# A change to a kernel

A Trainium2 kernel in Tile for eight cores. Each change is traced through the code before it is run; then its result is given, and at the end why.

## The inputs

From the reference program:

~~~python
D_MODEL = 2048
BATCH = 1
SEQ = 256
DEPTH = 2
RMS_EPS = 1e-6
GLA_WIDTH = D_MODEL // 2
GLA_HEADS = 4
GLA_KEY_WIDTH = GLA_WIDTH // 2
GLA_DK = GLA_KEY_WIDTH // GLA_HEADS
GLA_DV = GLA_WIDTH // GLA_HEADS
GLA_GATE_RANK = 16
GLA_GATE_TAU = 16.0
GLA_CHUNK = 64
GLA_SPLITS = (GLA_KEY_WIDTH, GLA_KEY_WIDTH, GLA_WIDTH, GLA_WIDTH, GLA_GATE_RANK)
GLA_COLS = sum(GLA_SPLITS)
RWKV_WIDTH = D_MODEL - GLA_WIDTH
RWKV_HEAD = 64
RWKV_HEADS = RWKV_WIDTH // RWKV_HEAD
RWKV_DECAY_LORA = max(32, int(round(1.8 * RWKV_WIDTH ** 0.5 / 32)) * 32)
RWKV_AAA_LORA = max(32, int(round(1.8 * RWKV_WIDTH ** 0.5 / 32)) * 32)
RWKV_GATE_LORA = max(32, int(round(0.6 * RWKV_WIDTH ** 0.8 / 32)) * 32)
RWKV_SPLITS = (RWKV_WIDTH, RWKV_WIDTH, RWKV_WIDTH, RWKV_DECAY_LORA, RWKV_AAA_LORA, RWKV_GATE_LORA)
RWKV_COLS = sum(RWKV_SPLITS)
RWKV_LN_EPS = RWKV_HEAD * 1e-5
MIX_IN_COLS = GLA_COLS + RWKV_COLS
MOBA_HEADS = 16
MOBA_HD = D_MODEL // MOBA_HEADS
MOBA_BLOCK = 256
~~~

The reference program's inputs, by name, type and shape, before any split over the cores:

~~~text
x: bfloat16 [1, 256, 2048]
norm_mix: bfloat16 [2, 2048]
norm_ffn: bfloat16 [2, 2048]
norm_final: bfloat16 [2048]
mix_in_w: bfloat16 [1, 2048, 6448]
gla_gate_w2: bfloat16 [1, 16, 512]
gla_gate_b: bfloat16 [1, 512]
gla_norm: bfloat16 [1, 256]
rwkv_mu: bfloat16 [1, 3360]
rwkv_w0: bfloat16 [1, 1024]
rwkv_w2: bfloat16 [1, 64, 1024]
rwkv_a0: bfloat16 [1, 1024]
rwkv_a2: bfloat16 [1, 64, 1024]
rwkv_g2: bfloat16 [1, 160, 1024]
rwkv_k_k: bfloat16 [1, 1024]
rwkv_k_a: bfloat16 [1, 1024]
rwkv_r_k: bfloat16 [1, 16, 64]
rwkv_ln_w: bfloat16 [1, 1024]
rwkv_ln_b: bfloat16 [1, 1024]
mix_out_w: bfloat16 [1, 2048, 2048]
attn_qkv_w: bfloat16 [1, 2048, 6144]
attn_out_w: bfloat16 [1, 2048, 2048]
ffn_gate_w: bfloat16 [2, 2048, 5632]
ffn_up_w: bfloat16 [2, 2048, 5632]
ffn_down_w: bfloat16 [2, 5632, 2048]
~~~

## The kernel

This version passes the check below. Parts that the changes do not touch are left out, as marked.

~~~python
import math
import numpy as np
from concourse import mybir
import concourse.bass as bass
AX = ("core_a", "core_b", "hbm")
BF = mybir.dt.bfloat16
F32 = mybir.dt.float32
U16 = mybir.dt.uint16
I32 = mybir.dt.int32
ACT = mybir.ActivationFunctionType
OP = mybir.AluOpType
XY = mybir.AxisListType
PE = mybir.EngineType.PE
ORD = {PE, mybir.EngineType.DVE, mybir.EngineType.Activation}
G8 = [list(range(8))]
KAPPA = -0.6065306597126334
K2 = 0.5 * KAPPA
SYNC = mybir.DependencyInfo(mybir.DependencyClass.Sync, mybir.DependencyReason.DATA)
NOSYNC = mybir.DependencyInfo(mybir.DependencyClass.NoSync, mybir.DependencyReason.DATA)
def input_shard_spec():
    col = (None, None, AX)
    return {
        "mix_in_w": col, "mix_out_w": col, "attn_out_w": col,
        "ffn_gate_w": col, "ffn_up_w": col, "ffn_down_w": (None, AX, None),
        "norm_ffn": (None, AX), "norm_final": (AX,),
        "rwkv_w0": (None, AX), "rwkv_a0": (None, AX), "rwkv_k_k": (None, AX), "rwkv_k_a": (None, AX),
        "rwkv_ln_w": (None, AX), "rwkv_ln_b": (None, AX), "rwkv_r_k": (None, AX, None),
        "rwkv_w2": col, "rwkv_a2": col, "rwkv_g2": col,
        "gla_gate_w2": (None, None, ("core_a", "core_b")), "gla_gate_b": (None, ("core_a", "core_b")),
        "gla_norm": (None, "hbm"),
    }
EARLY = ("dl", "twa", "sqk", "th", "km", "rn", "kn", "am", "E2", "fk", "sg")
MERGE = ("n2", "d20", "d21", "d30", "d31", "dl00", "dl01", "dl10", "dl11", "X00", "X01", "X10", "X11")
def const_tables():
# ... lines 35 to 39 left out
    def blk(b):
        return (i[:, None] // b == i[None, :] // b).astype(np.float32)
# ... lines 42 to 50 left out
    D = (s - (t + 128)).astype(np.float32)
    M = np.where(D <= 0, 0.0, -1e30).astype(np.float32)
# ... lines 53 to 59 left out
def kernel(tc, ins, outs):
# ... lines 61 to 67 left out
    pid = nc.partition_id()
    V, S, T, GP = nc.vector, nc.scalar, nc.tensor, nc.gpsimd
    dma = nc.sync.dma_start
    NCB = cb_np.shape[1]
    with tc.sbuf_pool(name="wp", bufs=1) as wp, tc.sbuf_pool(name="sb", bufs=1) as sb, \
# ... lines 73 to 76 left out
        def ov(h, region, shape, dt, name):
            n = int(np.prod(shape[1:])) * (4 if dt == F32 else 2)
            o = bump.get((h, region), 6688 if region == "m" else 0)
            bump[(h, region)] = o + (n + 31) // 32 * 32
            return (mx0, mx1)[h].tile(shape, dt, name=name, offset=o)
        later_tiles = {}
        def lt(h, shape, dt, name):
            if (h, name) not in later_tiles:
                later_tiles[(h, name)] = ov(h, "l", shape, dt, f"{name}_l{h}")
            return later_tiles[(h, name)]
        def pt(name, bank):
            return psp.tile([128, 512], F32, name=name, tag=f"{bank}_{half[0]}")
        def ptb(name, bank):
            return psp.tile([128, 8, 128], BF, name=name, tag=f"{bank}_{half[0]}")
        def mm(out, lhsT, rhs, start=True, stop=True):
            return T.matmul(out, lhsT, rhs, start=start, stop=stop)
        def rsqrt_mean(y, ss, n, eps, nm):
            t = sb.tile([128, 2], F32, name="nt_" + nm)
            V.tensor_scalar(t[:, 0:1], ss, 0.5 / n, 0.5 * eps, OP.mult, OP.add)
            V.tensor_scalar(y.bitcast(I32), t[:, 0:1].bitcast(I32), -0.5, 1597463007.0 - 2.0 ** 22, OP.mult, OP.add)
            for _ in range(2):
                V.scalar_tensor_tensor(t[:, 1:2], y, t[:, 0:1], y, OP.mult, OP.mult)
                V.scalar_tensor_tensor(y, t[:, 1:2], 1.5, y, OP.subtract, OP.mult)
        g2 = nc.gpsimd.dma_start
        idt = sb.tile([128, 128], BF, name="idt")
        pr0 = sb.tile([16, 128], BF, name="pr0")
        x_sb = [sb.tile([128, 2048], BF, name=f"x_sb{h}", tag=f"t1{h}") for h in range(2)]
        wm = wp.tile([128, 16, 806], BF, name="wm", tag="w_a")
        def ld_wm(a, b):
            dma(out=wm[:, a:b, :], in_=ins["mix_in_w"][0, a * 128:b * 128, :].rearrange("(k p) c -> p k c", p=128))
        q2 = nc.scalar.dma_start
        pr = sb.tile([12, 128], BF, name="pr")
# ... lines 109 to 119 left out
        ident = idt[:]
        lw2 = sb.tile([128, 5, 128], BF, name="lw2")
# ... lines 122 to 128 left out
        cb = sb.tile([128, NCB], BF, name="cb")
# ... lines 130 to 132 left out
        pr2 = sb.tile([6, 128], BF, name="pr2")
        dma(out=pr2[0:2, :], in_=ins["norm_mix"][1, bass.ds(pid * 256, 256)].rearrange("(k p) -> k p", p=128))
        dma(out=pr2[2:6, :], in_=ins["norm_ffn"][:, :].rearrange("l (k p) -> (l k) p", p=128))
        fb = sb.tile([128, 640], BF, name="fb")
# ... lines 137 to 140 left out
        def wdma(out, in_, gate=None):
            i = dma(out=out, in_=in_)
            if gate:
                tc.add_manual_dep(i.ins, pins[gate].ins.name, SYNC, reason="gate")
            n = 3 if len(flight) < 20 else 2
            if len(flight) >= 3:
                tc.add_manual_dep(i.ins, flight[-n].ins.name, SYNC, reason="throttle")
            elif flight_gate:
                tc.add_manual_dep(i.ins, flight_gate[0].ins.name, SYNC, reason="gate")
            flight.append(i)
        flight_gate = []
        wmo = wp.tile([128, 16, 256], BF, name="wmo", tag="w_o")
        wg, wu, wd = [None, None], [None, None], [None, None]
        def load_mo():
            for c in range(4):
                wdma(wmo[:, 4 * c:4 * c + 4, :], ins["mix_out_w"][0, c * 512:(c + 1) * 512, :].rearrange("(k p) c -> p k c", p=128))
        def load_gu(l):
            wg[l] = [wp.tile([128, 2, 704], BF, name=f"wg{l}{c}", tag=f"w_g{c}") for c in range(8)]
            wu[l] = [wp.tile([128, 2, 704], BF, name=f"wu{l}{c}", tag=f"w_u{c}") for c in range(8)]
            for c in range(8):
                wdma(wg[l][c][:], ins["ffn_gate_w"][l, c * 256:(c + 1) * 256, :].rearrange("(k p) c -> p k c", p=128))
                wdma(wu[l][c][:], ins["ffn_up_w"][l, c * 256:(c + 1) * 256, :].rearrange("(k p) c -> p k c", p=128))
        def load_dn(l):
            wd[l] = wp.tile([128, 6, 2048], BF, name=f"wd{l}", tag="w_a")
            for k in range(5):
                wdma(wd[l][:, k, :], ins["ffn_down_w"][l, k * 128:(k + 1) * 128, :], (("qk1", "ff00")[1 - l]) if k == 0 else None)
            wdma(wd[l][0:64, 5, :], ins["ffn_down_w"][l, 640:704, :])
        half[0] = 0
        S.preload_act_table_set("exp_and_others")
        p0 = ptb("p0", "b")
        T.transpose(p0[:, 0, 0:16], pr0[:, :], ident[0:16, 0:16])
        pb0 = sb.tile([128, 16], BF, name="pb0")
        V.tensor_copy(pb0[:], p0[:, 0, 0:16])
        hres = [sb.tile([128, 2, 128], F32, name=f"hres{h}") for h in range(2)]
        Pgb = wp.tile([128, 2, 8, 806], BF, name="Pgb", tag="w_p")
        Pg = [Pgb[:, h, :, :] for h in range(2)]
        xgb = sb.tile([128, 2, 16, 128], BF, name="xgb", tag="t2")
        pps, sss, pk_ = {}, {}, {}
        def x_tr(h, c):
            half[0] = h
            p = ptb(f"xt{h}{c}", f"c{c}")
            for k in range(8):
                T.transpose(p[:, k, :], x_sb[h][:, (8 * c + k) * 128:(8 * c + k + 1) * 128], ident)
            for a in (0, 4):
                k = 8 * c + a
                V.tensor_tensor(xgb[:, h, k:k + 4, :], p[:, a:a + 4, :], pb0[:, k:k + 4].unsqueeze(2).to_broadcast([128, 4, 128]), OP.mult)
        def x_ss(h):
            ss = sss[h] = sb.tile([128, 2], F32, name=f"ssx{h}")
            sq = (mx0, mx1)[h].tile([128, 2048], BF, name=f"sqx{h}", offset=2048)
            S.activation(sq[:], x_sb[h][:], ACT.Square, accum_out=ss[:, 0:1])
            rsqrt_mean(ss[:, 1:2], ss[:, 0:1], 2048, 1e-6, f"x{h}")
            half[0] = h
            pps[h] = [pt(f"pp{h}{j}", "bg"[j]) for j in range(2)]
        def proj_k(h, k):
            for j in range(2):
                i = mm(pps[h][j][:, 0:403], xgb[:, h, k, :], wm[:, k, j * 403:(j + 1) * 403], k == 0, k == 15)
                if j == 0:
                    pk_[h, k] = i
        def proj_send(h):
            ss, pp = sss[h], pps[h]
            po = (mx0, mx1)[h].tile([128, 806], BF, name=f"po{h}", offset=6144)
            S.activation(po[:, 0:403], pp[0][:, 0:403], ACT.Copy, scale=ss[:, 1:2])
            i = V.tensor_scalar(po[:, 403:806], pp[1][:, 0:403], ss[:, 1:2], None, OP.mult)
            if h == 0:
                flight_gate.append(i)
            with tc.collective(replica_groups=G8, shared_outs=[Pg[h]], sems=1, stream=f"s{h}") as cc:
                i = cc.remote_dma_broadcast_einops(Pg[h], po[:], remote_sem=cc.sems[0], repeat="R p f -> S p R f")
                cc.wait_inc(cc.sems[0], i, acquire=[Pg[h]])
        def own_x(h):
            half[0] = h
            p = ptb(f"xr{h}", "g")
            for c in range(2):
                T.transpose(p[:, c, :], x_sb[h][:, bass.ds(pid * 256 + c * 128, 128)], ident)
            S.copy(hres[h][:], p[:, 0:2, :])
            if h == 0:
                T.transpose(p[:, 2, 0:6], pr2[:, :], ident[0:6, 0:6])
                V.tensor_copy(pf[:, 0:5], p[:, 2, 0:5])
                V.tensor_copy(pf[:, 17:18], p[:, 2, 5:6])
        x_ss(0)
        x_ss(1)
        with tc.manual_schedule(engines={PE}):
# ... lines 222 to 232 left out
            for k in range(2):
                proj_k(1, k)
            T.transpose(psw[:, 0, 0:12], pr[:, :], ident[0:12, 0:12])
            for k in range(2, 16):
                proj_k(1, k)
# ... lines 238 to 241 left out
        pf = sb.tile([128, 28], F32, name="pf")
        V.tensor_copy(pf[:, 5:17], psw[:, 0, 0:12])
        V.tensor_scalar(pf[:, 18:20], pf[:, 11:13], 0.5, None, OP.mult)
        V.tensor_scalar(pf[:, 20:21], pf[:, 14:15], 0.5, None, OP.mult)
        V.tensor_scalar(pf[:, 21:22], pf[:, 14:15], -0.5, 1.0, OP.mult, OP.add)
        V.memset(pf[:, 22:23], 10.0 * math.log(2.0))
        V.memset(pf[:, 23:24], -K2)
        V.memset(pf[:, 24:25], K2)
        V.memset(pf[:, 25:26], -0.5)
        V.memset(pf[:, 26:27], 0.5)
        V.memset(pf[:, 27:28], 64e-5)
        gc16 = sb.tile([128, 2], F32, name="gc16")
        V.memset(gc16[:, 0:1], -1.0 / 16)
        V.memset(gc16[:, 1:2], 1.0 / 16)
        rkb = sb.tile([128, 2], BF, name="rkb")
        V.tensor_scalar(rkb[:], cb[:, C_HM:C_HM + 2], pf[:, 15:16], None, OP.mult)
        ones_t = sb.tile([128, 128], F32, name="ones_t")
        V.memset(ones_t[:], 1.0)
        ones_f = ones_t[:]
        m4 = cb[:, C_M4:C_M4 + 512].bitcast(U16)
        m8 = cb[:, C_B8:C_B8 + 128].bitcast(U16)
        minc = cb[:, C_M4 + 128:C_M4 + 256].bitcast(U16)
        one_b = cb[:, C_ONE:C_ONE + 1]
        stA = {}
        trw = [sb.tile([128, 6, 132], BF, name=f"trw{h}") for h in range(2)]
        V.memset(trw[0][:, :, 0:1], 0.0)
        attm_ = [sb.tile([128, 128], BF, name=f"attm{h}") for h in range(2)]
        sc4_ = [[sb.tile([128, 4, 128], BF, name=f"sc4{h}{j}") for j in range(2)] for h in range(2)]
        nd1_ = [sb.tile([128, 2, 128], BF, name=f"nd1{h}") for h in range(2)]
        CS_ = [sb.tile([128, 129], F32, name=f"CS{h}") for h in range(2)]
        for h in range(2):
# ... lines 273 to 276 left out
            V.memset(CS_[h][:, 0:1], 0.0)
        lns, tanhs, pins, later, steps = {}, {}, {}, [], {}
        def mixer(h, oT):
            half[0] = h
            P = Pg[h].rearrange("p r f -> p (r f)")
            merge = {}
            attm, sc4, nd1, CS = attm_[h], sc4_[h], nd1_[h], CS_[h]
            def w(shape, dt, nm):
                reg = "e" if nm in EARLY else "t" if nm in MERGE else "m"
                if reg == "t" and nm in merge:
                    return merge[nm]
                merge[nm] = ov(h, reg, shape, dt, f"{nm}_{h}")
                return merge[nm]
            def after(pin, i):
                if h == 1:
                    tc.add_manual_dep(i.ins, pins[pin].ins.name, NOSYNC, reason="order")
            def before(k, i):
                if h == 0:
                    tc.add_manual_dep(pk_[1, k].ins, i.ins.name, NOSYNC, reason="order")
            def slot(key, i):
                if h == 1:
                    tc.add_manual_dep(steps[key].ins, i.ins.name, NOSYNC, reason="order")
                return i
            def tanh(out, in_, **kw):
                i = S.activation(out, in_, ACT.Tanh, **kw)
                if h == 1:
                    tc.add_manual_dep(pins["lnset"].ins, i.ins.name, NOSYNC, reason="act table")
                tanhs.setdefault(h, []).append(i)
                return i
            def ln(out, in_, **kw):
                i = S.activation(out, in_, ACT.Ln, **kw)
                tc.add_manual_dep(i.ins, pins["lnset"].ins.name, NOSYNC, reason="act table")
                lns.setdefault(h, []).append(i)
            hd = pid // 2
            pr_ = ptb(f"prw{h}", "b")
            i = T.transpose(pr_[:, 3, :], P[:, 6160:6288], ident)
            if h == 1:
                tc.add_manual_dep(i.ins, pins["sc0"].ins.name, NOSYNC, reason="order")
            T.transpose(pr_[:, 4, :], P[:, 6288:6416], ident)
            T.transpose(pr_[:, 5, :], P[:, 6320:6448], ident)
            for j in range(3):
                before(7, T.transpose(pr_[:, j, :], P[:, bass.ds(pid * 128 + 3088 + 1024 * j, 128)], ident))
            tr = trw[h]
            if h == 1:
                V.tensor_copy(tr[:, :, 0:1], trw[0][:, :, 128:129])
            slot(("d3", 1), V.tensor_copy(tr[:, 3:6, 1:129], pr_[:, 3:6, :]))
            slot(("d3", 0), S.copy(tr[:, 0:3, 1:129], pr_[:, 0:3, :]))
            pg = ptb(f"pgla{h}", "g")
            T.transpose(pg[0:16, 2, :], P[:, 3072:3088], ident)
            T.transpose(pg[:, 0, :], P[:, bass.ds(hd * 128, 128)], ident)
            before(8, T.transpose(pg[:, 1, :], P[:, bass.ds(hd * 128 + 512, 128)], ident))
            lr = w([128, 6, 128], BF, "lr")
            dl = w([128, 6, 128], BF, "dl")
            twa = w([128, 128], BF, "twa")
            th = w([128, 2, 128], F32, "th")
            sqk = w([128, 128], BF, "sqk")
            km = w([128, 2], F32, "km")
            rn = w([128, 128], F32, "rn")
            kn = w([128, 128], F32, "kn")
            am = w([128, 128], F32, "am")
            sg = w([128, 2, 128], F32, "sg")
            sgb = w([128, 2, 128], BF, "sgb")
            E1 = w([128, 129], F32, "E1")
            E2 = w([128, 128], F32, "E2")
            fk = w([128, 128], F32, "fk")
            gq = w([128, 128], F32, "gq")
            gl = w([16, 128], BF, "gl")
            qk_ = w([128, 2, 128], BF, "qkT")
            az = w([128, 128], F32, "az")
            la = w([128, 128], F32, "la")
            rk = w([128, 2, 128], BF, "rk")
            bt = w([128, 128], BF, "bt")
            kt = w([128, 128], BF, "kt")
            pwa = pt(f"pwa{h}", "c0")
            pk = pt(f"pk{h}", "c1")
            pz = pt(f"pz{h}", "g")
            og = P[:, bass.ds(pid * 128 + 2048, 128)]
            def shift(j):
                return V.scalar_tensor_tensor(lr[:, j, :], dl[:, j, :], pf[:, 5 + j:6 + j], tr[:, j, 1:129], OP.mult, OP.add)
            with tc.manual_schedule(engines={mybir.EngineType.DVE, mybir.EngineType.Activation} if h == 0 else {mybir.EngineType.SP}):
                V.tensor_tensor(dl[:, 3:6, :], tr[:, 3:6, 0:128], tr[:, 3:6, 1:129], OP.subtract)
                slot(("X", 0, 1), shift(3))
                slot(("D", 0, 0), tanh(twa[:], lr[:, 3, :]))
                before(9, mm(pwa[:, 128:256], lw2[:, 1, :], lr[:, 3, :]))
                i = mm(pwa[:, 0:128], lw2[:, 0, :], twa[:])
                before(10, i)
                slot(("px", 1, 0), i)
                V.tensor_tensor(dl[:, 0:3, :], tr[:, 0:3, 0:128], tr[:, 0:3, 1:129], OP.subtract)
                slot(("D", 0, 1), shift(1))
                GP.tensor_scalar(lr[:, 0, :], dl[:, 0, :], pf[:, 5:6], None, OP.mult)
                GP.tensor_tensor(lr[:, 0, :], lr[:, 0, :], tr[:, 0, 1:129], OP.add)
                slot(("X", 1, 0), tanh(th[:, 0, :], pwa[:, 0:128], scale=0.5, bias=pf[:, 18:19]))
                S.activation(sqk[:], lr[:, 1, :], ACT.Square, scale=pf[:, 13:14])
                i = mm(pk[:, 0:128], cb[:, C_B64:C_B64 + 128], sqk[:])
                before(12, i)
                slot(("px", 2, 0), i)
                slot(("D", 1, 0), tanh(th[:, 1, :], pwa[:, 128:256], scale=0.5, bias=pf[:, 19:20]))
                V.tensor_copy(gl[:], pg[0:16, 2, :])
                mm(pz[:, 0:128], lw2[0:16, 4, :], gl[:])
                V.tensor_tensor_scan(CS[:, 1:129], ones_f, th[:, 0, :], 0.0, OP.add, OP.add)
                slot(("X", 1, 1), V.tensor_scalar(km[:], pf[:, 23:25], CS[:, 64:65], None, OP.mult))
                V.tensor_scalar(kn[:], pk[:, 0:128], 1e-24, 0.5, OP.max, OP.mult)
                V.tensor_scalar(rn[:].bitcast(I32), kn[:].bitcast(I32), -0.5, 1597463007.0 - 2.0 ** 22, OP.mult, OP.add)
                S.activation(E1[:], CS[:], ACT.Exp, scale=K2, bias=km[:, 0:1])
                S.activation(fk[:], th[:, 1, :], ACT.Identity, scale=pf[:, 20:21], bias=pf[:, 21:22])
                S.activation(E2[:], CS[:, 1:129], ACT.Exp, scale=-K2, bias=km[:, 1:2])
                fill = [lambda: shift(4), lambda: shift(5),
                        lambda: V.tensor_tensor(rk[:, 1, :], lr[:, 0, :], E1[:, 1:129], OP.mult),
                        lambda: V.tensor_tensor(fk[:], fk[:], lr[:, 1, :], OP.mult),
                        lambda: V.tensor_tensor(kt[:], fk[:], E2[:], OP.mult)]
                for n_ in range(2):
                    V.tensor_tensor(am[:], rn[:], rn[:], OP.mult)
                    fill.pop(0)()
                    V.tensor_tensor(am[:], am[:], kn[:], OP.mult)
                    fill.pop(0)()
                    V.scalar_tensor_tensor(rn[:], am[:], 1.5, rn[:], OP.subtract, OP.mult)
                    if n_ == 0:
                        fill.pop(0)()
                        slot(("X", 2, 0), tanh(sg[:], lr[:, 4:6, :], scale=0.5))
                        tanh(gq[:], og, scale=0.5)
                S.activation(am[:], th[:, 1, :], ACT.Identity, scale=-0.5, bias=pf[:, 25:26])
                V.scalar_tensor_tensor(kn[:], lr[:, 1, :], pf[:, 13:14], rn[:], OP.mult, OP.mult)
                V.tensor_tensor(rk[:, 0, :], kn[:], E1[:, 0:128], OP.mult)
                V.tensor_tensor(am[:], am[:], kn[:], OP.mult)
                V.tensor_tensor(bt[:], am[:], E2[:], OP.mult)
                S.copy(qk_[:], pg[:, 0:2, :])
            S.activation(az[:], pz[:, 0:128], ACT.Abs, bias=pf[:, 16:17])
            S.activation(az[:], az[:], ACT.Exp, scale=-1.0)
            V.tensor_scalar(la[:], pz[:, 0:128], pf[:, 16:17], 0.0, OP.add, OP.min)
            if h == 0:
                pins["lnset"] = S.preload_act_table_set("natural_log_exp_and_others")
                for t_ in tanhs[h]:
                    tc.add_manual_dep(pins["lnset"].ins, t_.ins.name, NOSYNC, reason="act table")
            ln(az[:], az[:], bias=1.0)
            rkk = w([128, 128], BF, "rkk")
            psc = [pt(f"psc{h}{j}", f"c{j}") for j in range(2)]
            for j in range(2):
                q = slice(64 * j, 64 * j + 64)
                mm(psc[j][:, 256:512], bt[q, :], rk[q, :, :])
            for j in range(2):
                V.copy_predicated(nd1[:, j, :], m8, psc[j][:, 256:384])
            for j in range(2):
                q = slice(64 * j, 64 * j + 64)
                pins[f"sc{h}"] = mm(psc[j][:, 0:256], kt[q, :], rk[q, :, :])
            m_ = pf[:, 7:8]
            i = GP.tensor_scalar(lr[:, 2, :], dl[:, 2, :], m_, None, OP.mult)
            if h == 0:
                tc.add_manual_dep(i.ins, pins["sc0"].ins.name, NOSYNC, reason="order")
            GP.tensor_tensor(lr[:, 2, :], lr[:, 2, :], tr[:, 2, 1:129], OP.add)
            i = GP.tensor_tensor(rkk[:], lr[:, 0, :], fk[:], OP.mult)
            if h == 0:
                tc.add_manual_dep(i.ins, pins["sc0"].ins.name, NOSYNC, reason="order")
            pn = ptb(f"pn{h}", "b")
            for j in range(2):
                T.transpose(pn[:, j, :], nd1[:, j, :], ident)
            nd0 = w([128, 2, 128], BF, "nd0")
            S.copy(nd0[:], pn[:, 0:2, :])
            p1 = w([128, 2, 2, 128], BF, "p1")
            V.tensor_tensor(p1[:, :, 1, :], nd1[:], ident.unsqueeze(1).to_broadcast([128, 2, 128]), OP.add)
            V.tensor_tensor(p1[:, :, 0, :], nd0[:], ident.unsqueeze(1).to_broadcast([128, 2, 128]), OP.add)
            S.activation(sgb[:], sg[:], ACT.Identity, scale=0.5, bias=pf[:, 26:27])
            for j in range(2):
                V.copy_predicated(sc4[j][:].rearrange("p a t -> p (a t)"), m4, psc[j][:])
            lv = w([128, 2, 4, 128], BF, "lv")
            for j in range(2):
                i = GP.tensor_tensor(lv[:, j, :, :], sc4[j][:, 2, :].unsqueeze(1).to_broadcast([128, 4, 128]),
                                 cb[:, C_LEV:C_LEV + 512].rearrange("p (l t) -> p l t", l=4), OP.mult)
                after("op0", i)
            def evac(j, dst, src, key=None):
                if h == 0 and j == 1:
                    i = V.tensor_copy(dst, src)
                else:
                    i = S.copy(dst, src)
                if h == 0 and key:
                    steps[key] = i
            pa = pt(f"pa{h}", "b")
            pav = pa[:].rearrange("p (j a t) -> p j a t", j=2, a=2)
            for j in range(2):
                mm(pav[:, j, 0, :], nd1[:, j, :], nd0[:, j, :])
                mm(pav[:, j, 1, :], nd0[:, j, :], nd1[:, j, :])
            n2 = w([128, 2, 2, 128], BF, "n2")
            S.copy(n2[:], pav[:])
            def grow(name, j, d, parts, extra=None):
                p = pt(name, f"c{j}")
                v = p[:, 0:384].rearrange("p (a t) -> p a t", a=3)
                with tc.manual_schedule(engines={PE}):
                    mm(v[:, 0:2, :], ident, d, True, False)
                    for a_ in range(2):
                        mm(v[:, a_, :], parts[a_][0], parts[a_][1], False, a_ == 1)
                    if extra:
                        mm(v[:, 2, :], extra[0], extra[1])
                return v
            ds = []
            for j in range(2):
                v = grow(f"pb{h}{j}", j, p1[:, j], ((n2[:, j, 1, :], p1[:, j, 0, :]), (p1[:, j, 0, :], n2[:, j, 1, :])),
                         (n2[:, j, 0, :], n2[:, j, 1, :]))
                d = w([128, 3, 128], BF, f"d2{j}")
                evac(j, d[:], v)
                ds.append(d)
            for j in range(2):
                d = ds[j]
                v = grow(f"pd{h}{j}", j, d[:, 0:2, :], ((d[:, 2, :], d[:, 0, :]), (d[:, 0, :], d[:, 2, :])))
                dn = w([128, 2, 128], BF, f"d3{j}")
                evac(j, dn[:], v[:, 0:2, :], ("d3", j))
                ds[j] = dn
            own_x(h)
            pv = ptb(f"pv{h}", "g")
            T.transpose(pv[:, 0, :], lr[:, 2, :], ident)
            if h == 0:
                T.transpose(pv[:, 1, :], kt[:], ident)
                T.transpose(pv[:, 2, :], bt[:], ident)
            nv = 3 if h == 0 else 1
            vt = w([128, 3, 128], BF, f"vt{h}")
            S.copy(vt[:, 0:nv, :], pv[:, 0:nv, :])
            def solve_rhs():
                s0 = None
                if h == 1:
                    s0 = w([128, 128], BF, "s0")
                    em = w([128, 1], F32, "em")
                    S.activation(em[:], CS[:, 64:65], ACT.Exp, scale=K2)
                    V.tensor_scalar(s0[:], stA["rw"][:], em[:], None, OP.mult)
                prh = pt(f"prh{h}", "g")
                with tc.manual_schedule(engines={PE}):
                    if h == 1:
                        mm(prh[:, 0:128], rk[:, 0, :], s0[:], True, False)
                    for j in range(2):
                        v_ = slice(64 * j, 64 * j + 64)
                        mm(prh[:, v_], sc4[j][:, 0, :], vt[:, 0, v_], h == 0, h == 0 or j == 1)
                rhs = w([128, 128], BF, "rhs")
                S.copy(rhs[:], prh[:, 0:128])
                return s0, rhs
            if h == 0:
# ... lines 509 to 513 left out
            bon = w([128, 130], F32, "bon")
            S.copy(bon[:], pG[:, 0:130])
            BB = w([128, 128], F32, "BB")
            LG = w([128, 128], F32, "LG")
            for j in range(2):
                v_ = slice(64 * j, 64 * j + 64)
                V.scalar_tensor_tensor(BB[:, v_], vt[:, 0, v_], bon[:, 128 + j:129 + j], fb[:, 128 + 64 * j:192 + 64 * j], OP.mult, OP.add)
            after("op0", GP.tensor_tensor(BB[:], BB[:], bon[:, 0:128], OP.mult))
            after("op0", GP.tensor_tensor(LG[:], fb[:, 0:128], bon[:, 0:128], OP.mult))
            for l in range(4):
                for j in range(2):
                    d = ds[j]
                    px = pt(f"px{h}{l}{j}", f"c{j}")
                    i = mm(px[:, 0:128], lv[:, j, l, :], d[:, 0, :])
                    if h == 0:
                        steps["px", l, j] = i
                    if h == 1 and l == 0:
                        tc.add_manual_dep(i.ins, pins["op0"].ins.name, NOSYNC, reason="order")
                    if h == 1 and l == 1:
                        later.append(i)
                    X = w([128, 128], BF, f"X{l % 2}{j}")
                    evac(j, X[:], px[:, 0:128], ("X", l, j))
                    dn = w([128, 2, 128], BF, f"dl{l % 2}{j}")
                    if l < 3:
                        v = grow(f"py{h}{l}{j}", j, d[:, 0:2, :], ((d[:, 1, :], X[:]), (X[:], d[:, 1, :])))
                        evac(j, dn[:], v[:, 0:2, :], ("D", l, j))
                    else:
                        py = pt(f"py{h}{l}{j}", f"c{j}")
                        with tc.manual_schedule(engines={PE}):
                            mm(py[:, 0:128], ident, d[:, 1, :], True, False)
                            mm(py[:, 0:128], X[:], d[:, 1, :], False, True)
                        evac(j, dn[:, 1, :], py[:, 0:128])
                    ds[j] = dn
            if h == 1:
                s0, rhs = solve_rhs()
            pu = pt(f"pu{h}", "b")
            for j in range(2):
                v_ = slice(64 * j, 64 * j + 64)
                mm(pu[:, v_], ds[j][:, 1, :], rhs[:, v_])
            U = w([128, 128], BF, "U")
            S.copy(U[:], pu[:, 0:128])
            pY = pt(f"pY{h}", "c0")
            with tc.manual_schedule(engines={PE}):
                if h == 1:
                    mm(pY[:, 0:128], rk[:, 1, :], s0[:], True, False)
                    for j in range(2):
                        v_ = slice(64 * j, 64 * j + 64)
                        mm(pY[:, v_], sc4[j][:, 1, :], vt[:, 0, v_], False, False)
                    for j in range(2):
                        v_ = slice(64 * j, 64 * j + 64)
                        mm(pY[:, v_], sc4[j][:, 3, :], U[:, v_], False, j == 1)
                else:
                    for j in range(2):
                        v_ = slice(64 * j, 64 * j + 64)
                        mm(pY[:, v_], sc4[j][:, 1, :], vt[:, 0, v_], True, False)
                        mm(pY[:, v_], sc4[j][:, 3, :], U[:, v_], False, True)
            st = w([128, 2, 6], F32, "st")
            mv = w([128, 2, 2], F32, "mv")
# ... lines 572 to 577 left out
            for j in range(2):
                V.bn_aggr(mv[:, j, :], st[:, j, :])
            for j in range(2):
                v_ = slice(64 * j, 64 * j + 64)
                V.scalar_tensor_tensor(yn[:, v_], pY[:, v_], mv[:, j, 0:1], LG[:, v_], OP.subtract, OP.mult)
            rv = w([128, 2, 2], F32, "rv")
            V.tensor_scalar(rv[:, 0, :], mv[:, :, 1], 0.5, 32e-5, OP.mult, OP.add)
            V.tensor_scalar(rs[:].bitcast(I32), rv[:, 0, :].bitcast(I32), -0.5, 1597463007.0 - 2.0 ** 22, OP.mult, OP.add)
            for n_ in range(2):
                V.tensor_tensor(rv[:, 1, :], rs[:], rs[:], OP.mult)
                V.tensor_tensor(rv[:, 1, :], rv[:, 1, :], rv[:, 0, :], OP.mult)
                V.scalar_tensor_tensor(rs[:], rv[:, 1, :], 1.5, rs[:], OP.subtract, OP.mult)
            for j in range(2):
                v_ = slice(64 * j, 64 * j + 64)
                lasty = V.scalar_tensor_tensor(oc[:, 1, v_], yn[:, v_], rs[:, j:j + 1], BB[:, v_], OP.mult, OP.add)
            if h == 0:
                pS = pt("pS", "c1")
                with tc.manual_schedule(engines={PE}):
                    mm(pS[:, 0:128], vt[:, 1, :], vt[:, 0, :], True, False)
                    mm(pS[:, 0:128], vt[:, 2, :], U[:], False, True)
                srw = sb.tile([128, 128], F32, name="srw")
                V.scalar_tensor_tensor(srw[:], pS[:, 0:128], E1[:, 128:129], cb[:, C_B64:C_B64 + 128], OP.mult, OP.mult)
                stA["rw"] = srw
            GP.tensor_scalar(gq[:], gq[:], 0.5, 0.5, OP.mult, OP.add)
            GP.tensor_tensor(gq[:], gq[:], og, OP.mult)
            GP.tensor_tensor(gq[:], gq[:], fb[:, 256:384], OP.mult)
            V.tensor_tensor(la[:], la[:], az[:], OP.subtract)
            gc = w([128, 128], F32, "gc")
            V.tensor_tensor_scan(gc[:], ones_f, la[:], 0.0, OP.mult, OP.add)
            gm = w([128, 2], F32, "gm")
            V.tensor_scalar(gm[:], gc16[:], gc[:, 63:64], None, OP.mult)
            gE = w([128, 2, 128], F32, "gE")
            S.activation(gE[:, 0, :], gc[:], ACT.Exp, scale=1.0 / 16, bias=gm[:, 0:1])
            S.activation(gE[:, 1, :], gc[:], ACT.Exp, scale=-1.0 / 16, bias=gm[:, 1:2])
            qt = w([128, 128], BF, "qt")
            ktl = w([128, 128], BF, "ktl")
            V.scalar_tensor_tensor(qt[:], qk_[:, 0, :], 128 ** -0.5, gE[:, 0, :], OP.mult, OP.mult)
            V.tensor_tensor(ktl[:], qk_[:, 1, :], gE[:, 1, :], OP.mult)
            pat = pt(f"pat{h}", "g")
            after("op0", mm(pat[:, 0:128], ktl[:], qt[:]))
            V.copy_predicated(attm[:], minc, pat[:, 0:128])
            Vo = P[:, bass.ds(pid * 128 + 1024, 128)]
            Vx = P[:, bass.ds(hd * 512 - pid * 128 + 1152, 128)]
            if h == 1:
                gs0 = w([128, 256], BF, "gs0")
                gem = w([128, 1], F32, "gem")
                S.activation(gem[:], gc[:, 63:64], ACT.Exp, scale=1.0 / 16)
                V.tensor_scalar(gs0[:], stA["gl"][:], gem[:], None, OP.mult)
            po_ = pt(f"pog{h}", "g")
# ... lines 627 to 634 left out
            S.activation(osq[:], po_[:, 0:256], ACT.Square, accum_out=sso[:, 0:1])
            V.tensor_tensor(osb[:], po_[:, 0:128], gq[:], OP.mult)
            rsqrt_mean(sso[:, 1:2], sso[:, 0:1], 256, 1e-6, f"g{h}")
            V.tensor_scalar(oc[:, 0, :], osb[:], sso[:, 1:2], None, OP.mult)
            if h == 0:
                pkt = ptb("pkt", "g")
                T.transpose(pkt[:, 0, :], ktl[:], ident)
                ktm = w([128, 128], BF, "ktm")
                S.copy(ktm[:], pkt[:, 0, :])
                pSg = pt("pSg", "g")
                with tc.manual_schedule(engines={PE}):
                    mm(pSg[:, 128:256], ktm[:], Vx)
                    mm(pSg[:, 0:128], ktm[:], Vo)
                sgl = sb.tile([128, 256], F32, name="sgl")
# ... lines 649 to 651 left out
            for c in range(2):
                i = T.transpose(pot[:, c, :], oc[:, c, :], ident)
                tc.add_manual_dep(i.ins, lasty.ins.name, NOSYNC, reason="order")
            pins[f"oT{h}"] = S.copy(oT[:], pot[:, 0:2, :])
        bias = sb.tile([128, 2, 256], F32, name="bias")
        def make_bias():
            cf = lt(0, [128, 512], F32, "cf")
            slo = sb.tile([128, 2], F32, name="slo")
            g2(out=cf[:], in_=cf_d[:, 0:512])
            g2(out=slo[:], in_=sl_d[bass.ds(pid, 1), :].to_broadcast([128, 2]))
            g2(out=fb[:, 384:640], in_=ins["norm_final"][:].unsqueeze(0).to_broadcast([128, 256]))
            for j in range(2):
                i = V.scalar_tensor_tensor(bias[:, j, :], cf[:, 0:256], slo[:, j:j + 1], cf[:, 256:512], OP.mult, OP.add)
                tc.add_manual_dep(i.ins, pins["ff00"].ins.name, NOSYNC, reason="order")
        def gather(h, dst, src):
            with tc.collective(replica_groups=G8, shared_outs=[dst], sems=1, stream=f"s{h}") as cc:
                i = cc.remote_dma_broadcast_einops(dst, src, remote_sem=cc.sems[0], repeat="R p f -> S p R f")
                cc.wait_inc(cc.sems[0], i, acquire=[dst])
        def a2a(h, dst, src):
            with tc.collective(replica_groups=G8, shared_outs=[dst], sems=1, stream=f"s{h}") as cc:
                i = cc.remote_dma_broadcast_einops(dst, src, remote_sem=cc.sems[0], rearrange="R p S f -> S p R f")
                cc.wait_inc(cc.sems[0], i, acquire=[dst])
        oTt = [sb.tile([128, 2, 128], BF, name=f"oT{h}") for h in range(2)]
        oAllb = sb.tile([128, 2, 8, 256], BF, name="oAllb", tag="t2")
        oAll = [oAllb[:, h, :, :] for h in range(2)]
        pay = [sb.tile([128, 258], BF, name=f"pay{h}") for h in range(2)]
        hAll = [lt(h, [128, 8, 258], BF, "hAll") for h in range(2)]
        zrt = [sb.tile([128, 8, 256], BF, name=f"zr{h}", tag=f"t1{h}") for h in range(2)]
# ... lines 680 to 682 left out
        def hi_lo(h, ss):
            V.tensor_copy(pay[h][:, 256:257], ss)
            V.tensor_tensor(pay[h][:, 257:258], ss, pay[h][:, 256:257], OP.subtract)
        def gcols(stage):
            return ((2, 3), (0, 1), (4, 17))[stage]
        phs = {}
        def sqs(h, stage):
            half[0] = h
            sqh = lt(h, [128, 256], BF, "sqh")
            g = gcols(stage)
            S.activation(sqh[:].rearrange("p (c t) -> p c t", c=2), hres[h][:], ACT.Square)
            for c in range(2):
                V.tensor_scalar(pay[h][:, c * 128:(c + 1) * 128], hres[h][:, c, :], pf[:, g[c]:g[c] + 1], None, OP.mult)
        def pss(h):
            half[0] = h
            sqh = lt(h, [128, 256], BF, "sqh")
            p = pt(f"pss{h}", "b")
            for c in range(2):
                mm(p[:, 0:1], sqh[:, c * 128:(c + 1) * 128], one_b, c == 0, c == 1)
            hi_lo(h, p[:, 0:1])
            gather(h, hAll[h][:], pay[h][:])
        def og(h):
            gather(h, oAll[h], oTt[h][:].rearrange("p c t -> p (c t)"))
        def op(h, wo, mixer_order):
            half[0] = h
            ps_ = [pt(f"pop{h}{c}", f"c{c}") for c in range(2)]
            with tc.manual_schedule(engines={PE}):
                for c in range(2):
                    for n in range(16):
                        R, cc_ = n // 2, n % 2
                        kt_ = cc_ * 8 + R if mixer_order else 2 * R + cc_
                        pins[f"op{h}"] = mm(ps_[c][:, 0:128], wo[:, kt_, c * 128:(c + 1) * 128], oAll[h][:, R, cc_ * 128:(cc_ + 1) * 128], n == 0, n == 15)
            for c in range(2):
                V.tensor_tensor(hres[h][:, c, :], ps_[c][:, 0:128], hres[h][:, c, :], OP.add)
        def rstd(h):
            half[0] = h
            r = sb.tile([128, 4], F32, name=f"r{h}")
            V.reduce_sum(r[:, 0:1], hAll[h][:, :, 256:258], axis=XY.XY)
            rsqrt_mean(r[:, 1:2], r[:, 0:1], 2048, 1e-6, f"r{h}")
            return r
        fst, rs_ = {}, {}
        def rst(h, f):
            r = rs_[h] = rstd(h)
            if f:
                V.tensor_scalar(r[:, 2:3], r[:, 1:2], 0.5, None, OP.mult)
                V.tensor_tensor(r[:, 3:4], r[:, 2:3], r[:, 1:2], OP.mult)
        def gu(h, l, j, k0, k1):
# ... lines 730 to 735 left out
            with tc.manual_schedule(engines={PE}):
                for k in range(k0, k1):
                    xT = hAll[h][:, k // 2, (k % 2) * 128:(k % 2) * 128 + 128]
                    i = mm(pgt[:, 0:nj], xT, wg[l][k // 2][:, k % 2, js], k == 0, k == 15)
                    pins.setdefault(f"ff{h}{l}", i)
                    mm(pup[:, 0:nj], xT, wu[l][k // 2][:, k % 2, js], k == 0, k == 15)
        def silu(h, j):
            act = lt(h, [128, 704], BF, "act")
            sgt = lt(h, [128, 704], F32, "sgt")
            r = rs_[h]
            pgt, pup = fst[h]
            js = slice(j * 384, 384 + j * 320)
            nj = 384 - 64 * j
            S.activation(sgt[:, js], pgt[:, 0:nj], ACT.Tanh, scale=r[:, 2:3])
            V.scalar_tensor_tensor(sgt[:, js], sgt[:, js], 1.0, pgt[:, 0:nj], OP.add, OP.mult)
            V.scalar_tensor_tensor(act[:, js], pup[:, 0:nj], r[:, 3:4], sgt[:, js], OP.mult, OP.mult)
        def atr(h, j):
            half[0] = h
            act = lt(h, [128, 704], BF, "act")
            if j == 0:
                fst[h, "at"] = ptb(f"pact{h}", "c0")
            pat_ = fst[h, "at"]
            aT = lt(h, [128, 6, 128], BF, "aT")
            for k in range(3 * j, 3 * j + 3):
                n = 128 if k < 5 else 64
                T.transpose(pat_[0:n, k, :], act[:, k * 128:k * 128 + n], ident)
            if j == 0:
                S.copy(aT[:, 0:3, :], pat_[:, 0:3, :])
            else:
                S.copy(aT[:, 3:5, :], pat_[:, 3:5, :])
                V.tensor_copy(aT[0:64, 5, :], pat_[0:64, 5, :])
# ... lines 767 to 798 left out
        kT = sb.tile([128, 2, 256], BF, name="kT")
        vT = [sb.tile([128, 256], BF, name=f"vT{h}") for h in range(2)]
# ... lines 801 to 818 left out
        def pqt(h):
            half[0] = h
            qk = lt(h, [128, 512], BF, "qk")
            pq = ptb(f"pqT{h}", "b")
            for j in range(4):
                T.transpose(pq[:, j, :], qk[:, j * 128:(j + 1) * 128], ident)
            qT = lt(h, [128, 2, 128], BF, "qT")
            S.copy(qT[:], pq[:, 0:2, :])
            V.tensor_copy(kT[:, :, h * 128:(h + 1) * 128], pq[:, 2:4, :])
# ... lines 828 to 840 left out
        def soft(h):
            nk = 128 * (h + 1)
            lg, mx = lt(h, [128, 2, 256], F32, "lg"), lt(h, [128, 2], F32, "mx")
            pe_ = lt(h, [128, 2, 256], BF, "pe_")
            sm = lt(h, [128, 2], F32, "sm")
            for j in range(2):
                S.activation(pe_[:, j, 0:nk], lg[:, j, 0:nk], ACT.Exp, bias=mx[:, j:j + 1], accum_out=sm[:, j:j + 1])
            V.reciprocal(sm[:], sm[:])
            dg = lt(h, [128, 2, 128], BF, "dg")
            for j in range(2):
                V.tensor_scalar(dg[:, j, :], ident, sm[:, j:j + 1], None, OP.mult)
        def ppt(h):
            half[0] = h
            pe_ = lt(h, [128, 2, 256], BF, "pe_")
            dg = lt(h, [128, 2, 128], BF, "dg")
            pp_ = pt(f"ppt{h}", "b")[:].rearrange("p (a t) -> p a t", a=4)
            n = 0
            for j in range(2):
                for b in range(h + 1):
                    mm(pp_[:, n, :], pe_[:, j, b * 128:(b + 1) * 128], dg[:, j, :])
                    n += 1
            pT = lt(h, [128, 4, 128], BF, "pT")
            V.tensor_copy(pT[:, 0:n, :], pp_[:, 0:n, :])
        def poa(h):
            half[0] = h
            pT = lt(h, [128, 4, 128], BF, "pT")
            po = pt(f"poa{h}", "c0")
            n = 0
            with tc.manual_schedule(engines={PE}):
                for j in range(2):
                    for b in range(h + 1):
                        mm(po[:, j * 128:(j + 1) * 128], vT[b][:, j * 128:(j + 1) * 128], pT[:, n, :], b == 0, b == h)
                        n += 1
            S.copy(oTt[h][:], po[:, 0:256].rearrange("p (c t) -> p c t", c=2))
            og(h)
        hts = {}
        def fin1(h):
            half[0] = h
            hf = lt(h, [128, 256], F32, "hf")
            V.tensor_tensor(hf[:], phs[h][:, 0:256], hts[h][:].rearrange("p c t -> p (c t)"), OP.add)
            sqf = lt(h, [128, 256], BF, "sqh")
            ssf = sb.tile([128, 1], F32, name=f"ssf{h}")
            S.activation(sqf[:], hf[:], ACT.Square, accum_out=ssf[:])
            V.tensor_tensor(pay[h][:, 0:256], hf[:], fb[:, 384:640], OP.mult)
            hi_lo(h, ssf[:])
            gather(h, hAll[h][:], pay[h][:])
        def fin2(h):
            r = rstd(h)
            o = osb_
            def v(a, b):
                return o[:, h, a * 256:b * 256].rearrange("p (r f) -> p r f", r=b - a)
            S.activation(v(0, 3), hAll[h][:, 0:3, 0:256], ACT.Copy, scale=r[:, 1:2])
            V.tensor_scalar(v(3, 8), hAll[h][:, 3:8, 0:256], r[:, 1:2], None, OP.mult)
            nc.scalar.dma_start(out=outs[0][0, h * 128:(h + 1) * 128, 0:768], in_=o[:, h, 0:768])
            dma(out=outs[0][0, h * 128:(h + 1) * 128, 768:2048], in_=o[:, h, 768:2048])
        def res_tok(h):
            half[0] = h
            idf_t = lt(h, [128, 128], F32, "idf")
            V.tensor_copy(idf_t[:], ident)
            idf = idf_t[:]
            p = pt(f"prt{h}", "g")
            hb = lt(h, [128, 2, 128], F32, "htok")
            for c in range(2):
                T.transpose(p[:, c * 128:(c + 1) * 128], hres[h][:, c, :], idf)
            V.tensor_copy(hb[:], p[:, 0:256].rearrange("p (c t) -> p c t", c=2))
            hts[h] = hb
# ... lines 907 to 916 left out
        wqkv = wp.tile([128, 16, 3, 256], BF, name="wqkv", tag="w_p")
# ... lines 918 to 922 left out
        for i in later:
            tc.add_manual_dep(i.ins, pins["ff00"].ins.name, NOSYNC, reason="order")
# ... lines 925 to 927 left out
        with tc.manual_schedule(engines=ORD):
            silu(0, 1)
            op(1, wmo, True)
            wao = wp.tile([128, 16, 256], BF, name="wao", tag="w_o")
# ... lines 932 to 996 left out
            osb_ = sb.tile([128, 2, 2048], BF, name="o_sb", tag="t2")
# ... lines 998 to 1026 left out
~~~

## The check

Each version is built for the chip and then run in the instruction-level simulator with its race detector on. The run must end, and the outputs must be finite and agree with the reference within bounds. A version can fail by a data race, a semaphore race, a deadlock, NaN or inf, wrong values, a read of memory that it has not written, or a refusal by the build. The simulator fills memory that was never written with NaN and refuses most reads of bytes that still belong to an earlier tile. Tile gives a tile its slot at its first write; tiles of one tag take their slots in the order in which the code first writes them, while other ready work may be reordered; a deadlock over slots is found when the kernel is built.

## Change 1, to the kernel above

~~~diff
--- before.py
+++ after.py
@@ -299,14 +299,8 @@
                 return i
             def tanh(out, in_, **kw):
                 i = S.activation(out, in_, ACT.Tanh, **kw)
-                if h == 1:
-                    tc.add_manual_dep(pins["lnset"].ins, i.ins.name, NOSYNC, reason="act table")
                 tanhs.setdefault(h, []).append(i)
                 return i
-            def ln(out, in_, **kw):
-                i = S.activation(out, in_, ACT.Ln, **kw)
-                tc.add_manual_dep(i.ins, pins["lnset"].ins.name, NOSYNC, reason="act table")
-                lns.setdefault(h, []).append(i)
             hd = pid // 2
             pr_ = ptb(f"prw{h}", "b")
             i = T.transpose(pr_[:, 3, :], P[:, 6160:6288], ident)
@@ -315,6 +309,9 @@
             T.transpose(pr_[:, 4, :], P[:, 6288:6416], ident)
             T.transpose(pr_[:, 5, :], P[:, 6320:6448], ident)
             for j in range(3):
+                if h == 1 and j == 2:
+                    slot(("px", 0, 0), T.transpose(pr_[:, j, :], P[:, bass.ds(pid * 128 + 3088 + 1024 * j, 128)], ident))
+                    continue
                 before(7, T.transpose(pr_[:, j, :], P[:, bass.ds(pid * 128 + 3088 + 1024 * j, 128)], ident))
             tr = trw[h]
             if h == 1:
@@ -354,33 +351,49 @@
             def shift(j):
                 return V.scalar_tensor_tensor(lr[:, j, :], dl[:, j, :], pf[:, 5 + j:6 + j], tr[:, j, 1:129], OP.mult, OP.add)
             with tc.manual_schedule(engines={mybir.EngineType.DVE, mybir.EngineType.Activation} if h == 0 else {mybir.EngineType.SP}):
-                V.tensor_tensor(dl[:, 3:6, :], tr[:, 3:6, 0:128], tr[:, 3:6, 1:129], OP.subtract)
-                slot(("X", 0, 1), shift(3))
-                slot(("D", 0, 0), tanh(twa[:], lr[:, 3, :]))
+                slot(("X", 0, 1), V.tensor_tensor(dl[:, 3:6, :], tr[:, 3:6, 0:128], tr[:, 3:6, 1:129], OP.subtract))
+                slot(("D", 0, 1), shift(3))
+                slot(("X", 1, 0), tanh(twa[:], lr[:, 3, :]))
                 before(9, mm(pwa[:, 128:256], lw2[:, 1, :], lr[:, 3, :]))
                 i = mm(pwa[:, 0:128], lw2[:, 0, :], twa[:])
                 before(10, i)
-                slot(("px", 1, 0), i)
-                V.tensor_tensor(dl[:, 0:3, :], tr[:, 0:3, 0:128], tr[:, 0:3, 1:129], OP.subtract)
-                slot(("D", 0, 1), shift(1))
+                slot(("px", 2, 0), i)
+                slot(("X", 1, 1), V.tensor_tensor(dl[:, 0:3, :], tr[:, 0:3, 0:128], tr[:, 0:3, 1:129], OP.subtract))
+                if h == 1:
+                    for j in (4, 5):
+                        GP.tensor_scalar(lr[:, j, :], dl[:, j, :], pf[:, 5 + j:6 + j], None, OP.mult)
+                        GP.tensor_tensor(lr[:, j, :], lr[:, j, :], tr[:, j, 1:129], OP.add)
+                slot(("D", 1, 1), shift(1))
                 GP.tensor_scalar(lr[:, 0, :], dl[:, 0, :], pf[:, 5:6], None, OP.mult)
                 GP.tensor_tensor(lr[:, 0, :], lr[:, 0, :], tr[:, 0, 1:129], OP.add)
-                slot(("X", 1, 0), tanh(th[:, 0, :], pwa[:, 0:128], scale=0.5, bias=pf[:, 18:19]))
+                slot(("X", 2, 0), tanh(th[:, 0, :], pwa[:, 0:128], scale=0.5, bias=pf[:, 18:19]))
                 S.activation(sqk[:], lr[:, 1, :], ACT.Square, scale=pf[:, 13:14])
                 i = mm(pk[:, 0:128], cb[:, C_B64:C_B64 + 128], sqk[:])
                 before(12, i)
-                slot(("px", 2, 0), i)
-                slot(("D", 1, 0), tanh(th[:, 1, :], pwa[:, 128:256], scale=0.5, bias=pf[:, 19:20]))
+                slot(("px", 3, 0), i)
+                slot(("D", 2, 0), tanh(th[:, 1, :], pwa[:, 128:256], scale=0.5, bias=pf[:, 19:20]))
                 V.tensor_copy(gl[:], pg[0:16, 2, :])
+                S.copy(qk_[:], pg[:, 0:2, :])
                 mm(pz[:, 0:128], lw2[0:16, 4, :], gl[:])
                 V.tensor_tensor_scan(CS[:, 1:129], ones_f, th[:, 0, :], 0.0, OP.add, OP.add)
-                slot(("X", 1, 1), V.tensor_scalar(km[:], pf[:, 23:25], CS[:, 64:65], None, OP.mult))
+                slot(("X", 3, 1), V.tensor_scalar(km[:], pf[:, 23:25], CS[:, 64:65], None, OP.mult))
                 V.tensor_scalar(kn[:], pk[:, 0:128], 1e-24, 0.5, OP.max, OP.mult)
                 V.tensor_scalar(rn[:].bitcast(I32), kn[:].bitcast(I32), -0.5, 1597463007.0 - 2.0 ** 22, OP.mult, OP.add)
                 S.activation(E1[:], CS[:], ACT.Exp, scale=K2, bias=km[:, 0:1])
                 S.activation(fk[:], th[:, 1, :], ACT.Identity, scale=pf[:, 20:21], bias=pf[:, 21:22])
                 S.activation(E2[:], CS[:, 1:129], ACT.Exp, scale=-K2, bias=km[:, 1:2])
-                fill = [lambda: shift(4), lambda: shift(5),
+                S.activation(th[:, 1, :], th[:, 1, :], ACT.Identity, scale=-0.5, bias=pf[:, 25:26])
+                def gate():
+                    tanh(gq[:], og, scale=0.5)
+                    S.activation(az[:], pz[:, 0:128], ACT.Abs, bias=pf[:, 16:17])
+                    S.activation(az[:], az[:], ACT.Exp, scale=-1.0)
+                    if h == 0:
+                        S.preload_act_table_set("natural_log_exp_and_others")
+                        S.activation(az[:], az[:], ACT.Ln, bias=1.0)
+                        S.preload_act_table_set("exp_and_others")
+                def nop():
+                    pass
+                fill = [lambda: shift(4) if h == 0 else nop(), lambda: shift(5) if h == 0 else nop(),
                         lambda: V.tensor_tensor(rk[:, 1, :], lr[:, 0, :], E1[:, 1:129], OP.mult),
                         lambda: V.tensor_tensor(fk[:], fk[:], lr[:, 1, :], OP.mult),
                         lambda: V.tensor_tensor(kt[:], fk[:], E2[:], OP.mult)]
@@ -392,22 +405,22 @@
                     V.scalar_tensor_tensor(rn[:], am[:], 1.5, rn[:], OP.subtract, OP.mult)
                     if n_ == 0:
                         fill.pop(0)()
-                        slot(("X", 2, 0), tanh(sg[:], lr[:, 4:6, :], scale=0.5))
-                        tanh(gq[:], og, scale=0.5)
-                S.activation(am[:], th[:, 1, :], ACT.Identity, scale=-0.5, bias=pf[:, 25:26])
+                        tanh(sg[:], lr[:, 4:6, :], scale=0.5)
+                        if h == 0:
+                            gate()
                 V.scalar_tensor_tensor(kn[:], lr[:, 1, :], pf[:, 13:14], rn[:], OP.mult, OP.mult)
                 V.tensor_tensor(rk[:, 0, :], kn[:], E1[:, 0:128], OP.mult)
-                V.tensor_tensor(am[:], am[:], kn[:], OP.mult)
+                V.tensor_tensor(am[:], th[:, 1, :], kn[:], OP.mult)
                 V.tensor_tensor(bt[:], am[:], E2[:], OP.mult)
-                S.copy(qk_[:], pg[:, 0:2, :])
-            S.activation(az[:], pz[:, 0:128], ACT.Abs, bias=pf[:, 16:17])
-            S.activation(az[:], az[:], ACT.Exp, scale=-1.0)
             V.tensor_scalar(la[:], pz[:, 0:128], pf[:, 16:17], 0.0, OP.add, OP.min)
-            if h == 0:
-                pins["lnset"] = S.preload_act_table_set("natural_log_exp_and_others")
+            if h == 1:
+                gate()
+                lnset = S.preload_act_table_set("natural_log_exp_and_others")
                 for t_ in tanhs[h]:
-                    tc.add_manual_dep(pins["lnset"].ins, t_.ins.name, NOSYNC, reason="act table")
-            ln(az[:], az[:], bias=1.0)
+                    tc.add_manual_dep(lnset.ins, t_.ins.name, NOSYNC, reason="act table")
+                i = S.activation(az[:], az[:], ACT.Ln, bias=1.0)
+                tc.add_manual_dep(i.ins, lnset.ins.name, NOSYNC, reason="act table")
+                tc.add_manual_dep(lnset.ins, pins["oT0"].ins.name, NOSYNC, reason="order")
             rkk = w([128, 128], BF, "rkk")
             psc = [pt(f"psc{h}{j}", f"c{j}") for j in range(2)]
             for j in range(2):
@@ -436,7 +449,7 @@
             V.tensor_tensor(p1[:, :, 0, :], nd0[:], ident.unsqueeze(1).to_broadcast([128, 2, 128]), OP.add)
             S.activation(sgb[:], sg[:], ACT.Identity, scale=0.5, bias=pf[:, 26:27])
             for j in range(2):
-                V.copy_predicated(sc4[j][:].rearrange("p a t -> p (a t)"), m4, psc[j][:])
+                after("gn0", V.copy_predicated(sc4[j][:].rearrange("p a t -> p (a t)"), m4, psc[j][:]))
             lv = w([128, 2, 4, 128], BF, "lv")
             for j in range(2):
                 i = GP.tensor_tensor(lv[:, j, :, :], sc4[j][:, 2, :].unsqueeze(1).to_broadcast([128, 4, 128]),
@@ -590,6 +603,7 @@
             for j in range(2):
                 v_ = slice(64 * j, 64 * j + 64)
                 lasty = V.scalar_tensor_tensor(oc[:, 1, v_], yn[:, v_], rs[:, j:j + 1], BB[:, v_], OP.mult, OP.add)
+            pins[f"gn{h}"] = lasty
             if h == 0:
                 pS = pt("pS", "c1")
                 with tc.manual_schedule(engines={PE}):
~~~

### Trace

1. The diff, in order.
 - `tanh` loses its h=1 edge to `pins["lnset"]`, and `ln()` is removed.
 - For h=1, j=2, the P transpose into `pr_` (tag b_1) gets slot `("px",0,0)`.
 - The h=1 slots move to later keys.
 - For h=1, GP writes `lr[:,4]` and `lr[:,5]`.
 - `S.copy(qk_)` from `pg` (tag g) moves ahead of the `pz` matmul.
 - `th[:,1]` is rewritten in place, and `am` takes it directly.
 - `gate()` holds the gq tanh and the az Abs and Exp. For h=0 it also holds two table loads and the Ln.
 - h=1 gets its own `lnset`, ordered after `oT0`.
 - The sc4 `copy_predicated` gets an edge from `gn0`.
 - `pins["gn{h}"]` is set. No new tile or tag appears.

2. Do the new slot keys exist when h=1 looks them up? `steps["px", l, j]` is set for l=0..3 in h=0, so (0,0), (2,0) and (3,0) exist. `("X", l, j)` is passed to `evac` for every l, so (0,1), (1,0), (1,1), (2,0) and (3,1) exist. `("D", l, j)` is set only for l<3; the keys used are (0,1), (1,1) and (2,0). All are present.

3. Are these NOSYNC edges between instructions of one engine? With h=0, `evac` uses V for j=1 and S for j=0.
 - X(0,1), D(0,1), X(1,1), D(1,1) and X(3,1) are DVE, paired with the dl subtract, shift(3), the dl subtract, shift(1) and km, all on V.
 - X(1,0), X(2,0) and D(2,0) are ACT, paired with tanh calls.
 - The px keys pair with PE operations.

 Every edge stays on one queue, and none carries data.

4. Can the slot edges form a cycle? `slot` makes the h=0 step follow the h=1 operation. The h=1 chain is: transposes, tr copies (before d3), dl (before X(0,1)), shift(3) (before D(0,1)), twa (before X(1,0)), pwa matmul (before px(2,0)), th0 (before X(2,0)), pk matmul (before px(3,0)), km (before X(3,1)). The h=0 order is d3, px0, X0, D0, px1, X1, D1, px2, X2, D2, px3, X3. The pk matmul needs sqk, which needs shift(1), placed before D(1,1). Both sequences rise together. The h=1 operations need from h=0 only `sc0` and `trw[0]`, both earlier than d3. The j=2 transpose before px(0,0) needs Pg[1], the b_1 slot and the earlier transposes into `pr_`, the first of them ordered after `sc0`. No loop appears.

5. `gn0` and `lnset` edges: the sc4 predicated copies of h=1 follow `lasty` of h=0, both on DVE. `lasty` is set in mixer(0), and h=1 already reads `pins["sc0"]` from that call. Does `gn0` wait on h=1's sc4? Its ancestors in h=1 are the slotted early operations, ending with km and th1; none reads sc4. psc of h=1 merely holds c0_1 and c1_1 longer, and those tags carry the half's number, so h=0's px tiles do not share them. `lnset` follows `oT0` (`S.copy`, ACT); `oT0` has no ancestor among h=1's Ln, az or la. That graph is also acyclic.

6. Bank g: pg and pz share tag g_h, so pz's first write needs pg's readers finished. Those are the gl copy (V) and the qk_ copy (S). In the h=0 manual order, qk_ follows th1, which reads pwa and stands behind the sqk Square, which needs shift(1); none of the ACT work ahead of qk_ in the block reads pz. gl follows shift(1). gate's Abs, which reads pz, comes later on ACT. Had qk_ remained at the end of the ACT order, Abs would stand before a copy on which pz depends. The move to just after `V.tensor_copy(gl...)` closes it.

7. h=0 manual order between V and S: E1 needs km, which needs the scan of th0; th0 precedes on ACT. tanh(sg) needs lr[4] and lr[5]; in trip n_=0 the pops give shift(4), shift(5), then rk[1], all before sg on V. Trip n_=1 pops fk and then kt, so five pops use five entries. `gate()` waits on nothing from V after gl. la reads pz on V after the block, and ACT's Abs touches the same bank; Tile serializes same-bank engine pairs. No crossing wait is found.

8. `th` in place: fk = Identity(th1) is emitted first, then `S.activation(th[:, 1, :], th[:, 1, :], ... scale=-0.5, bias=-0.5)`. No later reader wants the original th1. The final `am = th1 * kn` equals the former two-step am. The Newton loop's am is dead by then. The value stays the same in fp32.

9. h=1 lr[4:6]: who writes it before tanh(sg)? The two GP pairs, after the second dl subtract, from dl[:,3:6] written earlier. Operands are SBUF only, `pf[:, 9:10]` and `pf[:, 10:11]` are per-partition scalars, and lr, dl and tr are SBUF, so GpSimd may touch them. GP to GP through lr stays on the same partitions and Tile tracks the tile. The product is rounded to bf16 before the add, as already happens for lr[0] and lr[2]: one small rounding on the gate input only.

10. Overlaid regions: EARLY and MERGE tiles share offsets from 0. EARLY sums to 1536+256+1024+256+32+512·3+1024+512+512 = 6688, exactly the "m" base; the `w` calls are unchanged. th's last reader is now `am`, still emitted before n2. sg is read by sgb before n2, and fk by rkk before n2. az and gq live in "m". No EARLY read follows a MERGE write in the code.

11. Table sets: h=0 loads the ln set, runs Ln, and reloads the exp set, in pinned ACT order. An h=1 tanh could fall between them only if ready that early. The Trainium skill's ScalarE page says the compiler back end puts a load before each activation that needs one, so a misplaced preload costs time. In h=1, Ln is ordered after `lnset`, which follows all h=1 tanhs; az Abs and Exp precede Ln by data.

12. Removed names: `pins["lnset"]` and `lns` have no remaining printed reader. Whether a left-out top-level line reads them cannot be seen, so no finding rests on it. `nop` and `gate` are defined inside the call; `gate` is used for h=1 after the block, where it is still in scope.

13. Weighing: no certain fault appears. The riskiest access is gate's read of pz inside the pinned ACT order; the moved `S.copy(qk_[:], pg[:, 0:2, :])` closes it. Next come the later slots, closed by the rising order in step 4. The version is expected to pass.

Verdict before the run: it passes the check (chance of passing: 77 in 100).

### Result

The version passed the check.

## Why change 1 passed

A near version deadlocked:

~~~text
concourse.bass_interp.DeadlockException: Deadlock detected!
Tile pz0_451 (needed by I-468, InstMatmult from kernel.py::92) is waiting for a slot of tag 'g_0' of pool 'ps' (bufs=1); all of that tag's slots are held by pgla0_423.
Tile xr1_1013 (needed by I-1014, InstMatmult from kernel.py::213) is waiting for a slot of tag 'g_1' of pool 'ps' (bufs=1); all of that tag's slots are held by pz1_890.
Tile pb10_975 (needed by I-978, InstMatmult from kernel.py::92) is waiting for a slot of tag 'c0_1' of pool 'ps' (bufs=1); all of that tag's slots are held by psc10_943.
[cut]
~~~

From that version to this one:

~~~diff
--- before.py
+++ after.py
@@ -374,4 +374,5 @@
                 slot(("D", 2, 0), tanh(th[:, 1, :], pwa[:, 128:256], scale=0.5, bias=pf[:, 19:20]))
                 V.tensor_copy(gl[:], pg[0:16, 2, :])
+                S.copy(qk_[:], pg[:, 0:2, :])
                 mm(pz[:, 0:128], lw2[0:16, 4, :], gl[:])
                 V.tensor_tensor_scan(CS[:, 1:129], ones_f, th[:, 0, :], 0.0, OP.add, OP.add)
@@ -385,7 +386,5 @@
                 def gate():
                     tanh(gq[:], og, scale=0.5)
-                    i = S.activation(az[:], pz[:, 0:128], ACT.Abs, bias=pf[:, 16:17])
-                    if h == 1:
-                        tc.add_manual_dep(i.ins, pins["oT0"].ins.name, NOSYNC, reason="order")
+                    S.activation(az[:], pz[:, 0:128], ACT.Abs, bias=pf[:, 16:17])
                     S.activation(az[:], az[:], ACT.Exp, scale=-1.0)
                     if h == 0:
@@ -414,5 +413,4 @@
                 V.tensor_tensor(am[:], th[:, 1, :], kn[:], OP.mult)
                 V.tensor_tensor(bt[:], am[:], E2[:], OP.mult)
-                S.copy(qk_[:], pg[:, 0:2, :])
             V.tensor_scalar(la[:], pz[:, 0:128], pf[:, 16:17], 0.0, OP.add, OP.min)
             if h == 1:
~~~

The easiest place to break was the tag `g_0`. The pool line in the message shows `bufs=1`, so `pz` gets its slot only when every reader of `pg` has run. Those readers are `V.tensor_copy(gl[:], ...)` and `S.copy(qk_[:], pg[:, 0:2, :])`.

For h=0 the block fixes the ACT order, and `gate()` puts an Abs that reads `pz` into that order. In the near version the `qk_` copy stood at the end of the block. Abs waited for the `pz` matmul, the matmul waited for the slot that `pgla0` held, and that slot waited for a copy queued behind Abs. The message names this pair: `pz0` waiting on `g_0`, held by `pgla0`. The rule comes from the message and the code.

The copy now stands before `mm(pz[:, 0:128], ...)`, behind ACT work that does not read `pz`, so the slot frees.

The other two message lines are likely consequences. In the near version `pz1`'s Abs was ordered after `oT0`, and the `sc4` copy that frees `psc10` is ordered after `gn0`; both belong to the stuck half. The passing version drops the Abs edge and keeps the `gn0` edge, which completes once half 0 runs.

On a chip. No chip run of this version is shown, and a pass in the simulator leaves that open.

The trace in hindsight. The forecast was right, and step 6 decided it: it described the cycle that the near version hit and quoted the move that removes it.

Step 7 is false in "`gate()` waits on nothing from V after gl". In the pinned ACT order gate stands after E1, which needs `km`, and after `tanh(sg)`, which needs `shift(5)`; both come from V after gl. V needs nothing from gate inside the block, so no cycle follows.

The sums recount: EARLY is 6688 bytes, and the fill list has five pops.

Step 1 is not exact in "The h=1 slots move to later keys": the slot on `tanh(sg[:], ...)` is dropped, the `d3` slots stay, and the two `dl` subtracts gain slots.

Step 12 left open what the left-out lines read; the pass settles that no left-out line breaks on `pins["lnset"]`. It also settles that the later slot keys form no cycle.

To carry over. When a read of a PSUM tile is moved into a pinned engine order, check that every reader on that engine of the tile holding the same single-slot tag before it stands earlier in that order, and that its readers on other engines need nothing from the moved read or from work behind it.
